# A change to a kernel

A Trainium2 kernel in Tile. Each change is traced through the code before it is run; then its result is given, and at the end why.

## The inputs

From the reference program:

~~~python
D_MODEL = 1024
BATCH = 1
SEQ = 256
DEPTH = 2
HEAD_DIM = 64
MOBA_HEADS = D_MODEL // (2 * HEAD_DIM)
NSA_HEADS = D_MODEL // (2 * HEAD_DIM)
NSA_KV_GROUPS = 2
NSA_HPG = NSA_HEADS // NSA_KV_GROUPS
MOBA_BLOCK = 256
MOBA_TOPK = 3
CMP_LEN = 32
CMP_STRIDE = 16
SLC_BLOCK = 64
SLC_TOPN = 16
WINDOW = 512
Q_CHUNK = 128
RMS_EPS = 1e-6
NEG = -1e9
FORCE_BONUS = 1e4
MOBA_W = MOBA_HEADS * HEAD_DIM
NSA_W = NSA_HEADS * HEAD_DIM
KV_W = NSA_KV_GROUPS * HEAD_DIM
SPLITS = [MOBA_W] * 4 + [NSA_W] + [KV_W] * 6 + [3 * NSA_HEADS] + [NSA_W]
D_IN = sum(SPLITS)
kernel_name = "hybrid_moba_nsa_sandwich_adaln"
_drawn_inputs = setup_inputs
def setup_inputs(seed: int = 0) -> dict:
    key = jax.random.key(seed)
    ks = jax.random.split(key, 16)
    L, D, dh = DEPTH, D_MODEL, HEAD_DIM
    nrm = lambda k, shape, s: jax.random.normal(k, shape, jnp.float32) * s
    return {
        "x": nrm(ks[0], (BATCH, SEQ, D), 1.0),
        "c": nrm(ks[1], (BATCH, D), 1.0),
        "w_ada": nrm(ks[2], (L, D, 3 * D), D ** -0.5),
        "b_ada": nrm(ks[3], (L, 3 * D), 0.01),
        "g_pre": 1.0 + nrm(ks[4], (L, D), 0.1),
        "g_post": 1.0 + nrm(ks[5], (L, D), 0.1),
        "w_in": nrm(ks[6], (L, D, D_IN), D ** -0.5),
        "w_out": nrm(ks[7], (L, D, D), D ** -0.5),
        "pe_k": nrm(ks[8], (L, CMP_LEN, dh), 0.1),
        "pe_v": nrm(ks[9], (L, CMP_LEN, dh), 0.1),
        "w_ck1": nrm(ks[10], (L, CMP_LEN * dh, dh), (CMP_LEN * dh) ** -0.5),
        "w_ck2": nrm(ks[11], (L, dh, dh), dh ** -0.5),
        "w_cv1": nrm(ks[12], (L, CMP_LEN * dh, dh), (CMP_LEN * dh) ** -0.5),
        "w_cv2": nrm(ks[13], (L, dh, dh), dh ** -0.5),
    }
def setup_inputs(seed=0):
    import zlib
    import numpy as np
    out = dict(_drawn_inputs(seed))
    spreads = {}
    factors = {'b_ada': 3.149, 'pe_k': 8.0}
    for name, (base, spread) in spreads.items():
        noise = np.random.default_rng([zlib.crc32(name.encode()), seed]).standard_normal(out[name].shape)
        drawn = base * np.exp(spread * noise) if base else spread * noise
        out[name] = __import__('jax').numpy.asarray(drawn.astype(out[name].dtype))
    for name, factor in factors.items():
        out[name] = (out[name] * factor).astype(out[name].dtype)
    return out
~~~

## The kernel

This version passes the check below. Parts that the changes do not touch are left out, as marked.

~~~python
import numpy as np
import concourse.bacc as bacc
import concourse.bass as bass
import concourse.tile as tile
from concourse import mybir
from concourse.bass_utils import run_bass_kernel_spmd
from concourse.masks import make_identity
F32 = mybir.dt.float32
F32R = mybir.dt.float32r
BF16 = mybir.dt.bfloat16
AF = mybir.ActivationFunctionType
OP = mybir.AluOpType
AX = mybir.AxisListType
PSUM = bass.MemoryType.PSUM
P = 128
S = 256
D = 1024
NT = S // P
KK = D // P
HD = 64
NH = 8
NG = 2
NBLK = 4
T_PAD = 16
# ... lines 25 to 28 left out
SLOPES = [2.0 ** (-(h + 1)) for h in range(NH)]
O_QM, O_KM, O_VM, O_ZM = 0, 512, 1024, 1536
O_QN = 2048
O_KC, O_VC, O_KS, O_VS, O_KW, O_VW = 2560, 2688, 2816, 2944, 3072, 3200
O_GL = 3328
O_ZN = 3352
D_IN = 3864
UNIT = 1024
STAGES = [(0, 1), (1, 1), (2, 2), (4, 2), (6, 2)]
HIGH_ENGINE = (1, 2, 2, 1, 1)
# ... lines 39 to 51 stand in the diff
    def __init__(self, tc, ins, out):
        self.tc = tc
        self.nc = tc.nc
        self.I = ins
        self.out = out
        self.depth = ins["w_ada"].shape[0]
# ... lines 58 to 64 stand in the diff
        self.n += 1
        return f"{base}_{self.n}"
    def tl(self, pool, shape, tag, dtype=F32, bufs=None):
        kw = {} if bufs is None else {"bufs": bufs}
        return pool.tile(shape, dtype, name=self.nm(tag), tag=tag, **kw)
    def constants(self):
        nc = self.nc
        cp = self.cp
        self.ident = cp.tile([P, P], F32, name="ident")
        make_identity(nc, self.ident)
        self.ones = cp.tile([P, 32], F32, name="ones")
        nc.vector.memset(self.ones, 1.0)
# ... lines 77 to 99 left out
        for qt in range(NT):
# ... lines 101 to 130 left out
        pc = self.tl(self.ps, [P, 512], "tr", bufs=2)
# ... lines 132 to 139 left out
    def load_mod_rows(self, l):
        self.rows = self.tl(self.mp, [40, P], "modrows")
        for n, a, b in (("b_ada", 0, 24), ("g_pre", 24, 32), ("g_post", 32, 40)):
            self.nc.sync.dma_start(self.rows[a:b, :],
                                   self.I[n][l].rearrange("(k p) -> k p", p=P))
    def mod_rows(self, bank=("tr", 2)):
        nc = self.nc
        pt = self.tl(self.ps, [P, 512], bank[0], bufs=bank[1])
        nc.tensor.transpose(pt[:, :40], self.rows, self.ident[:40, :40])
        mc = self.tl(self.mp, [P, 40], "modb", bufs=2)
        nc.vector.tensor_copy(mc, pt[:, :40])
        nc.vector.tensor_scalar_add(mc[:, 8:16], mc[:, 8:16], 1.0)
        self.mb = mc
        self.mod = self.tl(self.mp, [P, 24], "mod", bufs=2)
    def ada_loads(self, l, spec, slots=None):
        wv = self.I["w_ada"][l].rearrange("(k p) c -> p k c", p=P)
        nk = UNIT // (spec[0][2] * P)
        units = []
        for u in range(KK // nk):
            for part, k0, n in spec:
                if slots:
                    raw = slots[len(units)].rearrange("p (k c) -> p k c", k=nk)
                else:
                    raw = self.tl(self.rp, [P, nk, n * P], "raw")
                c0 = part * D + k0 * P
                self.nc.sync.dma_start(raw, wv[:, u * nk:(u + 1) * nk, c0:c0 + n * P])
                units.append(raw)
        return units
    def ada_on_pe(self, pm, spec, i, raw, done=0):
        n = spec[0][2]
        nk = UNIT // (n * P)
        turns = 4 // (n * len(spec))
        first = done // len(spec) * nk
        u, part = divmod(i, len(spec))
        for j in range(nk):
            k = u * nk + j
            for c in range(n):
                r = part * n + c if turns == 1 else part + 2 * (k % 2)
                self.nc.tensor.matmul(pm[32 * r:32 * r + 32, :P], self.csz[:, k, :],
                                      raw[:, j, c * P:(c + 1) * P],
                                      start=first <= k < first + turns,
                                      stop=k >= KK - turns and not done)
    def ada_on_dve(self, spec, units):
        nc = self.nc
        w = spec[0][2] * P
        nk = UNIT // w
        acc = self.tl(self.wp, [P, 512], "acc", bufs=2)
        for i, raw in enumerate(units):
            out = acc[:, (i % len(spec)) * w:(i % len(spec) + 1) * w]
            for j in range(nk):
                k = (i // len(spec)) * nk + j
                if k == 0:
                    nc.vector.tensor_scalar_mul(out, raw[:, j], self.cs[:, k:k + 1])
                else:
                    nc.vector.scalar_tensor_tensor(
                        out=out, in0=raw[:, j], scalar=self.cs[:, k:k + 1], in1=out,
                        op0=OP.mult, op1=OP.add)
        return acc
    def ada_sum(self, pm, acc, start=True):
        for j in range(4):
# ... lines 200 to 213 stand in the diff
        m = self.mod.rearrange("p (a k) -> p a k", k=KK)[box]
        at = lambda c: cols[:, c:c + parts * n].rearrange("p (a k) -> p a k", k=n)
        nc.vector.tensor_add(m, at(0), self.mb[:, :24].rearrange("p (a k) -> p a k", k=KK)[box])
        if n * parts < 4:
            nc.vector.tensor_add(m, m, at(2))
        for part, k0, n in spec:
            if part:
                c = part * 8 + k0
# ... lines 222 to 236 stand in the diff
            self.nc.tensor.matmul(pw[:, :P], self.ident, self.ident, start=True, stop=True)
    def gate_rows(self):
        nc = self.nc
        pt = self.tl(self.ps, [P, 512], "tr", bufs=2)
        nc.tensor.transpose(pt[:KK, :P], self.mod[:, 16:24], self.ident)
        row = self.tl(self.mp, [KK, P], "grow")
        nc.scalar.copy(row, pt[:KK, :P])
        dr = self.dp.tile([KK, P], F32, name=self.nm("gdram"), tag="gdram")
        nc.sync.dma_start(dr, row)
        G = self.tl(self.mp, [P, D], "modG")
        nc.sync.dma_start(G, dr.rearrange("k p -> (k p)").unsqueeze(0).broadcast_to([P, D]))
        return G
# ... lines 249 to 257 left out
    def xhat_square(self, t, pool, tag):
        h = self.tl(pool, [P, D], tag)
        ssq = self.tl(self.sp, [P, 2], "ssq")
        for half in range(2):
            cs = slice(half * 512, (half + 1) * 512)
            self.square(h[:, cs], self.x[t][:, cs], ssq[:, half:half + 1])
        return h, ssq
# ... lines 265 to 269 left out
    def hnorm(self, t):
# ... lines 271 to 274 left out
        ts = slice(t * P, (t + 1) * P)
# ... lines 276 to 293 left out
        raw = self.tl(self.rp, [P, UNIT], "raw")
# ... lines 295 to 301 left out
    def split_hi(self, unit, tags=None, eng=None):
        raw, nk, n = unit
        hi = self.tl(self.mp if tags else self.hp, [P, UNIT], tags[0] if tags else "hi", F32R)
# ... lines 305 to 309 left out
    def split_lo(self, unit, hi, tags=None):
        raw, nk, n = unit
        lo = self.tl(self.mp if tags else self.hp, [P, UNIT], tags[1] if tags else "lo", F32R)
# ... lines 313 to 315 left out
    def split(self, unit, tags=None):
        return self.split_lo(unit, self.split_hi(unit, tags), tags)
    def load_split(self, pieces, nk, n, tags=None):
        return self.split(self.load(pieces, nk, n), tags)
    def weights(self, w, cols, tags=()):
        n = sum(b - a for a, b in cols)
        step = UNIT // n
        wv = w.rearrange("(k p) c -> p k c", p=P)
        parts = []
        for k0 in range(0, KK, step):
            nk = min(step, KK - k0)
            hv, lv = self.load_split([wv[:, k0:k0 + nk, a:b] for a, b in cols], nk, n,
                                     tags[k0 // step] if k0 // step < len(tags) else None)
            parts += [(hv[:, j], lv[:, j]) for j in range(nk)]
        return parts
    def mm3(self, out, aH, aL, bH, bL, first, last):
        nc = self.nc
        nc.tensor.matmul(out, aL, bH, start=first, stop=False)
        nc.tensor.matmul(out, aH, bL, start=False, stop=False)
        nc.tensor.matmul(out, aH, bH, start=False, stop=last)
    def tok_mm(self, t, parts, evac):
        n = parts[0][0].shape[-1]
        pj = self.tl(self.ps, [P, 512], "pj", bufs=3)
        ts = slice(t * P, (t + 1) * P)
        for k in range(KK):
# ... lines 341 to 360 stand in the diff
        for i, n in enumerate(("pe_k", "pe_v")):
            nc.sync.dma_start(pe[16 * i:16 * i + 16, :],
                              self.I[n][l].rearrange("(m r) d -> m (r d)", r=2))
        ppe = self.tl(self.ps, [P, 512], "tr", bufs=2)
        nc.tensor.transpose(ppe[:, :32], pe, self.ident[:32, :32])
        R = self.cmpR = self.tl(self.mp, [P, 2, 8, 34], "cmpR")
        for i in range(2):
            src = pj[:, i * S:(i + 1) * S].rearrange("p (a m r) -> p a m r", m=8, r=2)
            for g in range(NG):
                for r in range(2):
                    o = R[r * HD:(r + 1) * HD, i, :, g * 16:(g + 1) * 16].rearrange("p m a -> p a m")
                    s = src[g * HD:(g + 1) * HD, :, :, r]
                    if (g + r) % 2:
                        nc.scalar.copy(o, s)
                    else:
# ... lines 376 to 382 stand in the diff
        w1v = []
        for n in ("w_ck1", "w_cv1"):
# ... lines 385 to 391 stand in the diff
        ph = self.tl(self.ps, [P, 512], "sc", bufs=2)
        for m in range(16):
            for i in range(2):
                nc.tensor.matmul(ph[i * HD:(i + 1) * HD, :33], w1v[i][:, m, :],
                                 R[:, i, m % 8, m // 8:m // 8 + 33],
                                 start=(m == 0), stop=(m == 15))
        hid = self.tl(sp, [P, 32], "hid", bufs=1)
        pb = self.tl(sp, [P, 1], "pbias", bufs=1)
        nc.vector.tensor_copy(pb, ph[:, 32:33])
        nc.vector.tensor_scalar_add(hid, ph[:, :32], pb)
        u = self.tl(sp, [P, 32], "gu", bufs=1)
        nc.vector.tensor_mul(u, hid, hid)
        nc.vector.tensor_scalar(u, u, 0.044715, 1.0, op0=OP.mult, op1=OP.add)
        nc.vector.tensor_mul(u, u, hid)
        nc.scalar.activation(u, u, AF.Tanh, scale=0.7978845608028654)
# ... lines 407 to 415 stand in the diff
        nc.vector.tensor_copy(self.kbd[0:HD, :, 0:16],
                              pk[0:HD, :32].rearrange("p (g t) -> p g t", g=NG))
        nc.vector.tensor_copy(self.kbd[HD:P, :, 16:32],
                              pk[HD:P, :32].rearrange("p (g t) -> p g t", g=NG))
# ... lines 420 to 442 stand in the diff
        nc.vector.tensor_reduce(mx, s, axis=AX.X, op=OP.max)
        nc.vector.tensor_tensor(s, s, mx.unsqueeze(2).broadcast_to([P, n, T_PAD]), op=OP.subtract)
        nc.scalar.activation(sv, sv, AF.Exp)
        sm = self.tl(self.sp, [P, n], "csm", bufs=1)
        nc.vector.tensor_reduce(sm, s, axis=AX.X, op=OP.add)
        nc.vector.reciprocal(sm, sm)
        nc.vector.tensor_mul(sm, sm, self.valid.rearrange("p q h -> p (q h)"))
        nc.vector.tensor_mul(sm.rearrange("p (q h) -> p q h", q=NT),
# ... lines 451 to 456 stand in the diff
                                sv[:, qt * P:(qt + 1) * P], self.ident)
        self.pct = self.tl(self.mp, [P, S], "pct")
        nc.scalar.copy(self.pct, pt[:, :S])
    def softmax(self, sc, h, spans, w):
        nc = self.nc
        n = len(spans)
        s = self.tl(self.wp, [P, 512], "S")
        mn = self.tl(self.sp, [P, n], "mn")
        sm = self.tl(self.sp, [P, n], "sm")
        for i, (a, b) in enumerate(spans):
            nc.vector.tensor_tensor_reduce(
                out=s[:, a:b], in0=sc[:, a:b], in1=self.bias[:, h, S - (b - a):S],
                scale=-1.0, scalar=3.0e38, op0=OP.add, op1=OP.min, accum_out=mn[:, i:i + 1])
            nc.scalar.activation(s[:, a:b], s[:, a:b], AF.Exp, bias=mn[:, i:i + 1], scale=-1.0,
                                 accum_out=sm[:, i:i + 1])
        nc.vector.reciprocal(sm, sm)
# ... lines 473 to 541 stand in the diff
                o = av[j * HD:(j + 1) * HD, :]
                vc = slice(h * HD, (h + 1) * HD)
                if kt == 0:
                    nc.tensor.matmul(o[:, :S], self.vm[:, 0, vc], pts[j][:, :S],
                                     start=True, stop=False)
                else:
                    nc.tensor.matmul(o[:, P:S], self.vm[:, 1, vc], pts[j][:, S:],
                                     start=False, stop=True)
        self.gate_out(av, b)
    def gate_out(self, av, blk):
        nc = self.nc
        y = self.tl(self.mp, [P, S], "ytmp", bufs=1)
        nc.vector.scalar_tensor_tensor(out=y, in0=av[:, :S], scalar=0.5,
                                       in1=self.z[blk // 4][:, blk % 4, :],
                                       op0=OP.mult, op1=OP.mult)
        nc.scalar.copy(self.yH[:, blk, :], y)
        nc.vector.tensor_sub(self.yL[:, blk, :], y, self.yH[:, blk, :].bitcast(F32))
    def out_weights(self, l, i):
        w = self.I["w_out"][l].rearrange("(k p) c -> p k c", p=P)
        k0 = (4, 0)[i]
        for c in range(4):
# ... lines 563 to 588 stand in the diff
        y = self.tl(self.tp, [P, D], "wide")
        part = None
        for i, (cs, po) in enumerate(pos):
            ssq = self.tl(self.sp, [P, 1], f"ssq{i}")
            junk = self.tl(self.wp, [P, 512], "S")
            self.square(junk[:, :po.shape[-1]], po, ssq)
            if i == len(pos) - 1:
                r = self.rstd(part, ssq)
            elif i:
# ... lines 598 to 607 left out
    def ev_a(self, t, pj):
# ... lines 609 to 613 left out
    def ev_v(self, a, b):
        return lambda t, pj: self.nc.scalar.copy(self.vm[:, t, a:b], pj)
    def ev_k(self, pj):
        nc = self.nc
        self.kH = self.tl(self.tp, [P, NG, 2, S], "wide", F32R)
        self.kL = self.tl(self.tp, [P, NG, 2, S], "wide", F32R)
# ... lines 620 to 645 left out
    def ev_q(self, dst, i, scale=0.125):
        return lambda pj: self.nc.scalar.activation(
            dst[:, 2 * i:2 * i + 2].rearrange("p b q -> p (b q)"), pj, AF.Copy, scale=scale)
    def ev_z(self, side, i):
        nc = self.nc
        def f(pj):
            o = self.z[side][:, 2 * i:2 * i + 2].rearrange("p b q -> p (b q)")
            nc.scalar.activation(o, pj, AF.Tanh, scale=0.5)
            nc.vector.scalar_tensor_tensor(out=o, in0=o, scalar=1.0, in1=pj,
                                           op0=OP.add, op1=OP.mult)
        return f
    def start_layer(self):
        self.hH = self.tl(self.mp, [P, KK, S], "hH", F32R)
        self.hL = self.tl(self.mp, [P, KK, S], "hL", F32R)
        self.vsw = self.tl(self.mp, [P, NT, 256], "vsw")
        self.gate = self.tl(self.mp, [P, NT, 24], "gate")
    def alloc_q(self):
        self.qn = self.tl(self.mp, [P, NBLK, S], "modG")
        self.qs = [self.tl(self.mp, [P, NBLK, S], f"qs{j}", F32R) for j in range(2)]
    COLS_A = [(O_VS, O_VS + 128), (O_VW, O_GL + 24)]
    VM0 = 232
    COLS_A0 = COLS_A + [(O_VM, O_VM + VM0)]
    COLS_C = [(O_KC, O_KC + 256)]
    COLS_K = [(O_KS, O_KS + 128), (O_KW, O_KW + 128)]
    def first_layer_start(self):
# ... lines 671 to 675 left out
        spec = [[(0, k, n), (1, k, n)] for k, n in STAGES]
        def loads(s):
            k, n = STAGES[s]
            slots = []
            while len(slots) < 2 * n:
                tag, m = tags.pop(0)
                t = self.tl(self.mp, [P, m, UNIT], tag)
                slots += [t[:, i] for i in range(m)]
            ada = self.ada_loads(l, spec[s], slots)
            ks = slice(k, k + n)
            cols = [self.COLS_A0, [(O_KC, O_KS + 128), (O_KW, O_KW + 128)],
                    [(O_QN, O_QN + 512)], [(O_ZN, O_ZN + 256)]]
            return ada, [self.load([wv[:, ks, a:b] for a, b in c], n, sum(b - a for a, b in c))
                         for c in cols]
        self.load_mod_rows(0)
        ua, uw = loads(0)
        self.warm(WARM[0])
# ... lines 693 to 699 stand in the diff
        pm = self.tl(self.ps, [P, 512], "av", bufs=1)
        def xt(t, q):
            pt = self.tl(self.ps, [P, 512], "tr", bufs=2)
            for j in range(4):
                k = q * 4 + j
                nc.tensor.transpose(pt[:, j * P:(j + 1) * P], xh[t][:, k * P:(k + 1) * P],
                                    self.ident)
            o = xT[q][:, :, t * P:(t + 1) * P]
            pv = pt.rearrange("p (j c) -> p j c", j=4)
            if q:
                nc.scalar.copy(o, pv)
# ... lines 711 to 730 left out
        def project_cols(ks, w, b):
            dst = banks[b // 2]
            w = w[1 + b // 4]
            bs = slice(b % 4 * P, (b % 4 + 1) * P)
# ... lines 735 to 738 left out
        for s, (k0, n) in enumerate(STAGES):
# ... lines 740 to 749 left out
            if s + 1 < len(STAGES):
                ua, uw = loads(s + 1)
                on_dve = ON_VECTOR[s]
                if on_dve:
                    acc = self.ada_on_dve(spec[s + 1], ua[:on_dve])
# ... lines 755 to 759 left out
            for b in range(10):
                if s + 1 < len(STAGES):
                    if b == 0:
                        pm = self.tl(self.ps, [P, 512], "tr", bufs=2)
# ... lines 764 to 766 left out
                    if ADA_AT[s][1] == b:
                        if on_dve:
                            self.ada_sum(pm, acc, False)
                        ev = self.ada_rows(pm)
                    if ADA_AT[s][2] == b:
                        self.ada_cols(spec[s + 1], ev)
                project_cols(ks, w, b)
        return pA, pC, pK, pQ, banks[4]
    def first_layer_rest(self, pA, pC, pK, pQ, pZ):
        nc = self.nc
        self.tables()
        for t in range(NT):
            self.ev_a(t, pA[t][:, :280])
            nc.scalar.copy(self.vm[:, t, :self.VM0], pA[t][:, 280:])
        self.ev_k(pK)
        self.compress_in(0, pC)
        self.alloc_q()
# ... lines 784 to 885 stand in the diff
            self.constants()
            self.load_x_c()
# ... lines 888 to 896 stand in the diff
    for name in NAMES:
        a = np.ascontiguousarray(inputs[name])
        key = f"in_{name}_dram"
        arrays[key] = a
        aps[name] = nc.dram_tensor(key, a.shape, mybir.dt.from_np(a.dtype),
                                   kind="ExternalInput").ap()
    out = nc.dram_tensor("out_0_dram", tuple(inputs["x"].shape), F32,
                         kind="ExternalOutput").ap()
# ... lines 905 to 908 left out
~~~

## The check

Each version is built for the chip and then run in the instruction-level simulator with its race detector on. The run must end, and the outputs must be finite and agree with the reference within bounds. A version can fail by a data race, a semaphore race, a deadlock, NaN or inf, wrong values, a read of memory that it has not written, or a refusal by the build. The simulator fills memory that was never written with NaN and refuses most reads of bytes that still belong to an earlier tile. Tile gives a tile its slot at its first write; tiles of one tag take their slots in the order in which the code first writes them, while other ready work may be reordered; a deadlock over slots is found when the kernel is built. The race detector takes semaphore waits and drains, with what follows from them, as order. Queue order serves between TensorE's matmuls and transposes, except in the row-tile case below; on another engine it does not order a compute instruction's write after an earlier compute instruction's read, whatever the distance. It also counts as data races, when nothing orders them, two engines on one PSUM bank and 32-partition quadrant, reads included; two matmuls from different row tiles of one tiling mode into one bank and quadrant; and two Pool instructions in which different Q7 cores both read or both write the same 16 partitions, the cores being counted from each operand's start partition. A wait on an engine's compute instruction covers its earlier compute instructions. Most reads of SBUF or PSUM bytes last written under another tensor's name are refused, padding included.

## Change 1, to the kernel above

~~~diff
--- before.py
+++ after.py
@@ -39,13 +39,21 @@
 ON_VECTOR = (0, 0, 2, 2)
 ADA_AT = [((1, 1), 2, 3), ((0, 0, 2, 2), 2, 3), ((6, 6), 6, 6), ((2, 5), 5, 6)]
 WARM = (1, 13, 6)
-PLAN = """
-0zn1 0cmp0 0cmp1 0vm0 0nsa0 0nsa3 0km0 0km1 0nsa2 0nsa1 0zm0 0wo0 0gate0 0qm0 0gate1 0gate2
-0qm1 0moba1 0next0 0next1:p 0moba0:s 0zm1:d 0next2 0moba2 0moba3:v 0next3 0wo1 0next4 0out0
-0post0 1h0 0out1 0post1 1V00:d 1h1 1V10 0na 1A0 1V01:d 1C:d 1V11 1A1 1K:d 1Q0 1Q1 1cmp0
-1cmp1 1zn1 1nsa2 1zn0 1nsa0:s 1qm0 1nsa1:t 1qm1 1gate0 1km1:d 1km0 1zm0 1nsa3:v 1moba0:tv
-1moba1:tv 1gate1 1zm1 1moba2 1moba3:s 1gate2 1wo0 1wo1 1out0 1post0 1out1 1post1
-""".split()
+PLANS = ["""
+c0 nS00 zn1.0 nS01 c1 g0 zn1.1 nT00 c2 nS10 vm.0 nT01 c3 vm.1 nS11 km0.0 c4 nT10 nS20 km0.1 nV0 g1
+nT11 qm0.0 nS21 nV1 G qm0.1 nT20 nS30 zm0.0 nT21 nS31 zm0.1 nV2 x0 x1 km1.0 nT30 mS0 km1.1 nT31 x2
+qm1.0 nV3 mT0 mS1 qm1.1 mV0 x3 zm1.0 mT1 mS2 zm1.1 mV1 x4 out0.0 out0.1 mT2 mS3 out1.0 mV2 out1.1
+mT3 out1.2 mV3 out0.2 out0.3 post0
+out1.3 out1.4 out1.5 post1
+""", """
+h0 A.0 V0.0 V1.0 h1 A.1 V0.1 V1.1 K.0 K.1 Q0.0 Q0.1 nS00 C.0 nS01 C.1 nT00 Q1.0 nT01 c0 nS10 Q1.1
+c1 nS11 zn0.0 c2 nT10 zn0.1 c3 nT11 nS20 qm0.0 c4 qm0.1 nV0 nS21 km0.0 nV1 nT20 nS30 km0.1 nT21 g0
+zn1.0 nS31 zn1.1 nV2 nT30 mS0 zm0.0 nT31 g1 zm0.1 nV3 mT0 mS1 G qm1.0 mV0 qm1.1 mT1 km1.0 mV1
+km1.1 mS2 zm1.0 mS3 zm1.1 mT2 out0.0 out0.1 mV2 mT3 out1.0 out1.1 mV3 out1.2 out0.2 out0.3 post0
+out1.3 out1.4 out1.5 post1
+"""]
+AHEAD = 4
+ON_DVE = {"1V0", "1V1"}
 NAMES = ["x", "c", "w_ada", "b_ada", "g_pre", "g_post", "w_in", "w_out",
          "pe_k", "pe_v", "w_ck1", "w_ck2", "w_cv1", "w_cv2"]
 class Trunk:
@@ -58,7 +66,8 @@
         self.n = 0
         self.how = ""
         self.used = set()
-        self.parts, self.pv, self.z = {}, {}, [None, None]
+        self.parts, self.z = {}, [None, None]
+        self.w, self.acc, self.prob, self.pts, self.po = {}, {}, {}, {}, {}
     def pool(self, name, bufs=1, **kw):
         return self.stack.enter_context(self.tc.tile_pool(name=name, bufs=bufs, **kw))
     def nm(self, base):
@@ -200,14 +209,15 @@
             self.nc.tensor.matmul(pm[32 * j:32 * j + 32, :P], self.ones,
                                   acc[:, j * P:(j + 1) * P], start=start, stop=True)
     def ada_rows(self, pm):
-        ev = self.tl(self.wp, [P, P], "accr", bufs=2)
+        ev = self.tl(self.wp, [P, P], "accr", bufs=1)
         self.nc.scalar.copy(ev, pm[:, :P])
         return ev
     def ada_cols(self, spec, ev):
-        nc = self.nc
         pc = self.tl(self.ps, [P, 512], "tr", bufs=2)
-        nc.tensor.transpose(pc[:, :P], ev, self.ident)
-        cols = pc[:, :P].rearrange("p (j r) -> p j r", r=32)[:, :, 0]
+        self.nc.tensor.transpose(pc[:, :P], ev, self.ident)
+        self.ada_mod(spec, pc[:, :P].rearrange("p (j r) -> p j r", r=32)[:, :, 0])
+    def ada_mod(self, spec, cols):
+        nc = self.nc
         part, k0, n = spec[0]
         parts = len(spec)
         box = (slice(None), slice(part, part + parts), slice(k0, k0 + n))
@@ -222,15 +232,15 @@
                 gc = 24 + 8 * (part - 1) + k0
                 nc.vector.tensor_mul(self.mod[:, c:c + n], self.mod[:, c:c + n],
                                      self.mb[:, gc:gc + n])
-    def ada(self, l, spec, on_pe):
-        units = self.ada_loads(l, spec)
-        pm = self.tl(self.ps, [P, 512], "tr", bufs=2)
-        if on_pe:
-            for i, raw in enumerate(units):
-                self.ada_on_pe(pm, spec, i, raw)
-        else:
-            self.ada_sum(pm, self.ada_on_dve(spec, units))
-        self.ada_cols(spec, self.ada_rows(pm))
+    def ada_start(self, l, spec):
+        self.acc[spec[0]] = self.ada_on_dve(spec, self.ada_loads(l, spec))
+    def ada_end(self, spec):
+        acc = self.acc.pop(spec[0])
+        pc = self.tl(self.ps, [P, 512], "tr", bufs=2)
+        for j in range(4):
+            self.nc.tensor.matmul(pc[:, j:j + 1], acc[:, j * P:(j + 1) * P], self.ones[:, 0:1],
+                                  start=True, stop=True)
+        self.ada_mod(spec, pc[:, :4])
     def warm(self, n):
         pw = self.tl(self.ps, [P, 512], "av", bufs=1)
         for _ in range(n):
@@ -341,20 +351,16 @@
             hv, lv = parts[k]
             self.mm3(pj[:, :n], self.hH[:, k, ts], self.hL[:, k, ts], hv, lv, k == 0, k == KK - 1)
         evac(t, pj[:, :n])
-    def col_chunk(self, l, cols, evac, t=None):
-        if t in (None, 0):
-            self.chunk = (self.weights(self.I["w_in"][l], cols),
-                          self.tl(self.ps, [P, 512], "pj", bufs=3))
-        parts, pj = self.chunk
-        lo, hi = (0, S) if t is None else (t * P, (t + 1) * P)
-        for b in range(2):
-            bs = slice(b * P, (b + 1) * P)
-            for k in range(KK):
-                hv, lv = parts[k]
-                self.mm3(pj[:, b * S + lo:b * S + hi], hv[:, bs], lv[:, bs],
-                         self.hH[:, k, lo:hi], self.hL[:, k, lo:hi], k == 0, k == KK - 1)
-        if hi == S:
-            evac(pj)
+    def col_piece(self, parts, b, evac):
+        if b == 0:
+            self.pj = self.tl(self.ps, [P, 512], "pj", bufs=3)
+        bs = slice(b * P, (b + 1) * P)
+        for k in range(KK):
+            hv, lv = parts[k]
+            self.mm3(self.pj[:, b * S:(b + 1) * S], hv[:, bs], lv[:, bs],
+                     self.hH[:, k], self.hL[:, k], k == 0, k == KK - 1)
+        if b == 1:
+            evac(self.pj)
     def compress_in(self, l, pj):
         nc = self.nc
         pe = self.tl(self.mp, [2 * 16, P], "pe")
@@ -376,7 +382,7 @@
                         nc.vector.tensor_copy(o, s)
             nc.vector.tensor_copy(R[:, i, :, 32:34].rearrange("p m c -> p c m"),
                                   ppe[:, i * 16:i * 16 + 16].rearrange("p (c m) -> p c m", c=2))
-    def compress_out(self, l):
+    def cmp0(self, l):
         nc = self.nc
         sp = self.sp
         R = self.cmpR
@@ -385,7 +391,7 @@
             w1 = self.tl(self.rp, [P, 16, HD], "raw")
             nc.sync.dma_start(w1, self.I[n][l].rearrange("(m p) c -> p m c", p=P))
             w1v.append(w1)
-        w2 = self.tl(self.mp, [P, P], "w2")
+        w2 = self.w2 = self.tl(self.mp, [P, P], "w2")
         nc.sync.dma_start(w2[0:HD, 0:HD], self.I["w_ck2"][l])
         nc.sync.dma_start(w2[0:HD, HD:P], self.I["w_ck2"][l])
         nc.sync.dma_start(w2[HD:P, 0:HD], self.I["w_cv2"][l])
@@ -407,9 +413,13 @@
         nc.vector.tensor_scalar(u, u, 1.0, 0.5, op0=OP.add, op1=OP.mult)
         gel = self.tl(sp, [P, NG, 16], "gelu", bufs=1)
         nc.vector.tensor_mul(gel.rearrange("p g t -> p (g t)"), u, hid)
-        grep = self.tl(sp, [P, NG, 4, 16], "gelr", bufs=1)
+        self.gel = gel
+        grep = self.grep = self.tl(sp, [P, NG, 4, 16], "gelr", bufs=1)
         for g in range(NG):
             nc.vector.tensor_copy(grep[HD:P, g], gel[HD:P, g:g + 1, :].broadcast_to([HD, 4, 16]))
+    def cmp1(self):
+        nc = self.nc
+        w2, gel, grep = self.w2, self.gel, self.grep
         pk = self.tl(self.ps, [P, 512], "tr", bufs=2)
         nc.tensor.matmul(pk[:, :32], w2[0:HD, :], gel[0:HD].rearrange("p g t -> p (g t)"),
                          start=True, stop=True)
@@ -420,23 +430,26 @@
         pv = self.tl(self.ps, [P, 512], "tr", bufs=2)
         nc.tensor.matmul(pv[:, :HD], grep[HD:P].rearrange("p g j t -> p (g j t)"),
                          w2[HD:P, 0:HD], start=True, stop=True)
-        self.vx = self.tl(self.mp, [P, NH, HD], "vx")
+        self.vx = self.tl(self.mp, [P, NH, HD], "cmpR")
         nc.vector.tensor_tensor(
             self.vx, pv[:, :HD].unsqueeze(1).broadcast_to([P, NH, HD]),
             self.hmask.unsqueeze(2).broadcast_to([P, NH, HD]), op=OP.mult)
-    def cmp_attn(self):
+    def cmp2(self):
         nc = self.nc
         pt = self.tl(self.ps, [P, 512], "tr", bufs=2)
         for b in range(NBLK):
             nc.tensor.matmul(pt[b * 32:b * 32 + 32, :S], self.kbd[:, b // 2, :],
                              self.qn[:, b, :], start=True, stop=True)
-        st = self.tl(self.wp, [P, 512], "S")
-        nc.scalar.copy(st[:, :S], pt[:, :S])
+        self.cst = self.tl(self.wp, [P, S], "S")
+        nc.scalar.copy(self.cst, pt[:, :S])
+    def cmp3(self):
+        nc = self.nc
+        st = self.cst
         sc = self.tl(self.ps, [P, 512], "sc", bufs=2)
         for qt in range(NT):
             nc.tensor.transpose(sc[:, qt * P:(qt + 1) * P], st[:, qt * P:(qt + 1) * P], self.ident)
         n = NT * NH
-        s = self.tl(self.wp, [P, n, T_PAD], "S")
+        s = self.cpr = self.tl(self.wp, [P, n, T_PAD], "S")
         sv = s.rearrange("p n t -> p (n t)")
         nc.vector.tensor_add(sv, sc[:, :n * T_PAD], self.cbias.rearrange("p q h t -> p (q h t)"))
         mx = self.tl(self.sp, [P, n], "cmx", bufs=1)
@@ -451,6 +464,9 @@
                              sm.rearrange("p (q h) -> p q h", q=NT),
                              self.gate.rearrange("p q (h i) -> p q h i", i=3)[:, :, :, 0])
         nc.vector.tensor_mul(s, s, sm.unsqueeze(2).broadcast_to([P, n, T_PAD]))
+    def cmp4(self):
+        nc = self.nc
+        sv = self.cpr.rearrange("p n t -> p (n t)")
         pt = self.tl(self.ps, [P, 512], "tr", bufs=2)
         for qt in range(NT):
             nc.tensor.transpose(pt[:, qt * P:(qt + 1) * P],
@@ -473,69 +489,75 @@
         if w is not None:
             nc.vector.tensor_mul(sm, sm, w)
         for i, (a, b) in enumerate(spans):
-            if b - a > P and "v" not in self.how or "s" in self.how:
+            if b - a > P:
                 nc.scalar.activation(s[:, a:b], s[:, a:b], AF.Copy, scale=sm[:, i:i + 1])
             else:
                 nc.vector.tensor_scalar_mul(s[:, a:b], s[:, a:b], sm[:, i:i + 1])
         return s
-    def transposed(self, blocks, alt):
+    def transposed(self, blocks):
         nc = self.nc
         pt = self.tl(self.ps, [P, 512], "tr", bufs=2)
         for i, blk in enumerate(blocks):
             nc.tensor.transpose(pt[:, i * P:(i + 1) * P], blk, self.ident)
         ps = self.tl(self.pp, [P, 3 * P], "PT")
-        if alt and "t" in self.how:
-            nc.vector.tensor_copy(ps, pt[:, :3 * P])
-        else:
-            nc.scalar.copy(ps, pt[:, :3 * P])
+        nc.scalar.copy(ps, pt[:, :3 * P])
         return ps
-    def nsa_block(self, b):
+    def nsa_scores(self, b, j):
+        nc = self.nc
+        g, h = b // 2, 2 * b + j
+        self.prob[b, j] = []
+        for qt in range(NT):
+            nk = (qt + 1) * P
+            sc = self.tl(self.ps, [P, 512], "sc", bufs=2)
+            o = sc[:, :2 * nk].rearrange("p (i k) -> p i k", i=2)
+            q = self.qs[j][:, b, qt * P:(qt + 1) * P]
+            nc.tensor.matmul(o, q, self.kL[:, g, :, :nk], start=True, stop=False)
+            nc.tensor.matmul(o, q, self.kH[:, g, :, :nk], start=False, stop=True)
+            self.prob[b, j].append(self.softmax(sc, h, [(0, nk), (nk, 2 * nk)],
+                                                self.gate[:, qt, 3 * h + 1:3 * h + 3]))
+    def nsa_turn(self, b, j):
+        s0, s1 = self.prob.pop((b, j))
+        self.pts[b, j] = [self.transposed([s0[:, i * P:(i + 1) * P], s1[:, i * S:i * S + P],
+                                           s1[:, i * S + P:(i + 1) * S]]) for i in range(2)]
+    def nsa_values(self, b):
         nc = self.nc
         g = b // 2
+        pts = [self.pts.pop((b, j)) for j in range(2)]
         av = self.tl(self.ps, [P, 512], "av", bufs=1)
-        pts = []
+        o = [av[j * HD:(j + 1) * HD, :] for j in range(2)]
         for j in range(2):
-            h = 2 * b + j
-            s01 = []
-            for qt in range(NT):
-                nk = (qt + 1) * P
-                sc = self.tl(self.ps, [P, 512], "sc", bufs=2)
-                o = sc[:, :2 * nk].rearrange("p (i k) -> p i k", i=2)
-                q = self.qs[j][:, b, qt * P:(qt + 1) * P]
-                nc.tensor.matmul(o, q, self.kL[:, g, :, :nk], start=True, stop=False)
-                nc.tensor.matmul(o, q, self.kH[:, g, :, :nk], start=False, stop=True)
-                s01.append(self.softmax(sc, h, [(0, nk), (nk, 2 * nk)],
-                                        self.gate[:, qt, 3 * h + 1:3 * h + 3]))
-            pts.append([self.transposed([s01[0][:, i * P:(i + 1) * P],
-                                         s01[1][:, i * S:i * S + P],
-                                         s01[1][:, i * S + P:(i + 1) * S]], i)
-                        for i in range(2)])
+            nc.tensor.matmul(o[j][:, :S], self.vx[:, 2 * b + j, :], self.pct,
+                             start=True, stop=False)
+        for kt in range(2):
+            for i in range(2):
+                vc = slice(i * P + g * HD, i * P + (g + 1) * HD)
+                for j in range(2):
+                    if kt == 0:
+                        nc.tensor.matmul(o[j][:, :S], self.vsw[:, 0, vc], pts[j][i][:, :S],
+                                         start=False, stop=False)
+                    else:
+                        nc.tensor.matmul(o[j][:, P:S], self.vsw[:, 1, vc], pts[j][i][:, S:],
+                                         start=False, stop=(i == 1))
+        self.gate_out(av, 4 + b)
+    def moba_scores(self, b):
+        nc = self.nc
+        rows = [slice(j * HD, (j + 1) * HD) for j in range(2)]
+        sc = [self.tl(self.ps, [P, 512], "sc", bufs=2) for _ in range(2)]
         for j in range(2):
-            h = 2 * b + j
-            nc.tensor.matmul(av[j * HD:(j + 1) * HD, :S], self.vx[:, h, :], self.pct,
-                             start=True, stop=False)
-        for i in range(2):
-            for j in range(2):
-                o = av[j * HD:(j + 1) * HD, :]
-                vc = slice(i * P + g * HD, i * P + (g + 1) * HD)
-                nc.tensor.matmul(o[:, :S], self.vsw[:, 0, vc], pts[j][i][:, :S],
-                                 start=False, stop=False)
-                nc.tensor.matmul(o[:, P:S], self.vsw[:, 1, vc], pts[j][i][:, S:],
-                                 start=False, stop=(i == 1))
-        self.gate_out(av, 4 + b)
-    def moba_block(self, b):
-        nc = self.nc
+            nc.tensor.matmul(sc[j][:, 0:P], self.qm[rows[j], b, 0:P], self.km[rows[j], b, 0:P],
+                             start=True, stop=True)
+        for j in range(2):
+            nc.tensor.matmul(sc[j][:, P:3 * P], self.qm[rows[j], b, P:S], self.km[rows[j], b, :],
+                             start=True, stop=True)
+        self.prob[b] = [self.softmax(sc[j], 2 * b + j, [(0, P), (P, 3 * P)], None)
+                        for j in range(2)]
+    def moba_turn(self, b):
+        self.pts[b] = [self.transposed([s[:, i * P:(i + 1) * P] for i in range(3)])
+                       for s in self.prob.pop(b)]
+    def moba_values(self, b):
+        nc = self.nc
+        pts = self.pts.pop(b)
         av = self.tl(self.ps, [P, 512], "av", bufs=1)
-        pts = []
-        for j in range(2):
-            rows = slice(j * HD, (j + 1) * HD)
-            sc = self.tl(self.ps, [P, 512], "sc", bufs=2)
-            nc.tensor.matmul(sc[:, 0:P], self.qm[rows, b, 0:P], self.km[rows, b, 0:P],
-                             start=True, stop=True)
-            nc.tensor.matmul(sc[:, P:3 * P], self.qm[rows, b, P:S], self.km[rows, b, :],
-                             start=True, stop=True)
-            s = self.softmax(sc, 2 * b + j, [(0, P), (P, 3 * P)], None)
-            pts.append(self.transposed([s[:, i * P:(i + 1) * P] for i in range(3)], j))
         for kt in range(2):
             for j in range(2):
                 h = 2 * b + j
@@ -563,26 +585,25 @@
             hv, lv = self.load_split([w[:, k0:k0 + 4, c * 256:c * 256 + 256]], 4, 256)
             for j in range(4):
                 self.parts[c, k0 + j] = (hv[:, j], lv[:, j])
-    def out_mm(self, t):
+    OUT = (((0, 512, (4, 5, 6, 7)), (512, D, (4, 5, 6, 7)),
+            (0, 512, (0, 1, 2, 3)), (512, D, (0, 1, 2, 3))),
+           ((0, 512, (4, 5, 6, 7)), (512, 768, (4, 5, 6, 7)), (768, D, (4, 5, 6, 7)),
+            (0, 512, (0, 1, 2, 3)), (512, 768, (0, 1, 2, 3)), (768, D, (0, 1, 2, 3))))
+    def out_piece(self, t, i):
+        a, b, ks = self.OUT[t][i]
         ts = slice(t * P, (t + 1) * P)
-        ks = ((4, 5, 6, 7), (0, 1, 2, 3))
-        if t:
-            cuts = [(0, 512), (512, 768), (768, D)]
-            order = [(i, k4) for i in range(len(cuts)) for k4 in ks]
-        else:
-            cuts = [(0, 512), (512, D)]
-            order = [(i, k4) for k4 in ks for i in range(len(cuts))]
-        pos = [self.tl(self.ps, [P, 512], tag, bufs=n)
-               for tag, n in (("pj", 3), ("pj", 3), ("sc", 2))[:len(cuts)]]
-        for i, k4 in order:
-            a, b = cuts[i]
+        if ks[0] == 4:
+            tag, n = (("av", 1), ("sc", 2))[i - 1] if t and i else ("pj", 3)
+            self.po[t, a] = self.tl(self.ps, [P, 512], tag, bufs=n)
+        po = self.po[t, a]
+        for k in ks:
             for c in range(a // 256, b // 256):
-                for k in k4:
-                    hv, lv = self.parts[c, k]
-                    self.mm3(pos[i][:, c * 256 - a:c * 256 - a + 256], self.yH[:, k, ts],
-                             self.yL[:, k, ts], hv, lv, k == 4 and c * 256 == a,
-                             k == 3 and c * 256 + 256 == b)
-        return [(slice(a, b), po[:, :b - a]) for (a, b), po in zip(cuts, pos)]
+                hv, lv = self.parts[c, k]
+                self.mm3(po[:, c * 256 - a:c * 256 - a + 256], self.yH[:, k, ts],
+                         self.yL[:, k, ts], hv, lv, k == 4 and c * 256 == a,
+                         k == 3 and c * 256 + 256 == b)
+    def pos(self, t):
+        return [(slice(a, b), self.po[t, a][:, :b - a]) for a, b, ks in self.OUT[t] if ks[0] == 4]
     def post(self, l, t, pos, G):
         nc = self.nc
         ts = slice(t * P, (t + 1) * P)
@@ -693,7 +714,7 @@
         self.silu_c()
         self.warm(WARM[1])
         xT = [self.tl(self.tp, [P, 4, S], "wide") for _ in range(2)]
-        sq = [self.xhat_square(t, self.mp, ("z", "modG")[t]) for t in range(NT)]
+        sq = [self.xhat_square(t, self.mp, ("z1", "modG")[t]) for t in range(NT)]
         xh = [self.xhat_scale(t, h, self.rstd(ssq[:, 0:1], ssq[:, 1:2]))
               for t, (h, ssq) in enumerate(sq)]
         self.start_layer()
@@ -784,102 +805,136 @@
         for i in range(2):
             self.ev_qn(i)(pQ[i])
         self.first("zn", 0)
-        self.z[1] = self.tl(self.mp, [P, 4, S], "z")
+        self.z[1] = self.tl(self.mp, [P, 4, S], "z1")
         self.ev_z(1, 0)(pZ)
-    def chunk_qm(self, l, i):
-        self.col_chunk(l, [(O_QM + 256 * i, O_QM + 256 * i + 256)], self.ev_q(self.qm, i))
-    def chunk_km(self, l, i):
-        self.col_chunk(l, [(O_KM + 256 * i, O_KM + 256 * i + 256)], self.ev_q(self.km, i, 1.0))
-    def chunk_z(self, l, side, i):
-        o = (O_ZM, O_ZN)[side] + 256 * i
-        self.col_chunk(l, [(o, o + 256)], self.ev_z(side, i))
-    def vm_parts(self, l, a, b):
-        return self.weights(self.I["w_in"][l], [(O_VM + a, O_VM + b)])
     def first(self, name, l):
         fresh = (name, l) not in self.used
         self.used.add((name, l))
         return fresh
-    def step(self, token):
-        l, (name, _, how) = int(token[0]), token[1:].partition(":")
-        kind, i = name.rstrip("0123456789"), name.lstrip("abcdefghijklmnopqrstuvwxyzACKQV")
-        i = int(i or 0)
-        self.how = how
-        if kind == "zn":
-            if self.first("zn", l):
-                self.z[1] = self.tl(self.mp, [P, 4, S], "z")
-            self.chunk_z(l, 1, i)
-        elif kind == "zm":
-            if self.first("zm", l):
-                self.z[0] = self.tl(self.mp, [P, 4, S], "z")
-            self.chunk_z(l, 0, i)
-        elif kind == "vm":
-            p = self.vm_parts(l, self.VM0, 512)
-            for t in range(NT):
-                self.tok_mm(t, p, self.ev_v(self.VM0, 512))
-        elif kind in ("qm", "km"):
+    def load_chunk(self, l, c):
+        self.how = "d" if f"{l}{c}" in ON_DVE else ""
+        w = self.I["w_in"][l]
+        i = int(c[-1]) if c[-1].isdigit() else 0
+        o = {"qm": O_QM, "km": O_KM, "zm": O_ZM, "zn": O_ZN, "Q0": O_QN, "Q1": O_QN,
+             "V0": O_VM, "V1": O_VM}.get(c[:2])
+        if c == "vm":
+            self.w[c] = self.weights(w, [(O_VM + self.VM0, O_VM + 512)])
+        elif c == "A":
+            self.w[c] = self.weights(w, self.COLS_A, (("qm", "km"), ("qs0", "qs1")))
+        elif c in ("C", "K"):
+            self.w[c] = self.weights(w, self.COLS_C if c == "C" else self.COLS_K)
+        elif c[:3] == "out":
+            self.out_weights(l, i)
+        else:
+            self.w[c] = self.weights(w, [(o + 256 * i, o + 256 * i + 256)])
+        self.how = ""
+    def piece(self, l, c, i):
+        if c[:3] == "out":
+            return self.out_piece(int(c[3]), i)
+        n = int(c[-1]) if c[-1].isdigit() else 0
+        w = self.w[c]
+        if c == "vm":
+            self.tok_mm(i, w, self.ev_v(self.VM0, 512))
+        elif c == "A":
+            self.tok_mm(i, w, self.ev_a)
+        elif c[0] == "V":
+            if self.first("vm", l):
+                self.vm = self.tl(self.mp, [P, NT, 512], "vm")
+            self.tok_mm(i, w, self.ev_v(256 * n, 256 * n + 256))
+        elif c[:2] in ("zn", "zm"):
+            side = c[1] == "n"
+            if self.first(c[:2], l):
+                self.z[side] = self.tl(self.mp, [P, 4, S], f"z{side:d}")
+            self.col_piece(w, i, self.ev_z(side, n))
+        elif c[:2] in ("qm", "km"):
             if self.first("qm", l):
                 self.qm = self.tl(self.mp, [P, NBLK, S], "qm")
                 self.km = self.tl(self.mp, [P, NBLK, S], "km")
-            (self.chunk_qm if kind == "qm" else self.chunk_km)(l, i)
-        elif kind == "cmp":
-            (self.cmp_attn if i else lambda: self.compress_out(l))()
-        elif kind in ("nsa", "moba"):
+            ev = self.ev_q(self.qm, n) if c[0] == "q" else self.ev_q(self.km, n, 1.0)
+            self.col_piece(w, i, ev)
+        elif c == "C":
+            self.col_piece(w, i, lambda pj: self.compress_in(l, pj))
+        elif c == "K":
+            self.col_piece(w, i, self.ev_k)
+        else:
+            if self.first("qs", l):
+                self.alloc_q()
+            self.col_piece(w, i, self.ev_qn(n))
+    def step(self, l, token):
+        kind, i = token.rstrip("0123456789"), token.lstrip("abcdefghijklmnopqrstuvwxyzGSTV")
+        n = [int(d) for d in i]
+        if kind == "c":
+            (lambda: self.cmp0(l), self.cmp1, self.cmp2, self.cmp3, self.cmp4)[n[0]]()
+        elif kind in ("nS", "nT", "nV", "mS", "mT", "mV"):
             if self.first("y", l):
                 self.yH = self.tl(self.mp, [P, KK, S], "yH", F32R)
                 self.yL = self.tl(self.mp, [P, KK, S], "yL", F32R)
-            (self.nsa_block if kind == "nsa" else self.moba_block)(i)
-        elif kind == "gate":
-            if i < 2:
-                self.ada(l, [(2, 4 * i, 4)], "p" in how)
+            {"nS": self.nsa_scores, "nT": self.nsa_turn, "nV": self.nsa_values,
+             "mS": self.moba_scores, "mT": self.moba_turn, "mV": self.moba_values}[kind](*n)
+        elif kind == "g":
+            self.ada_end(self.spec(token))
+        elif kind == "x" and n[0] == 0:
+            self.mod_rows()
+        elif kind == "x":
+            self.ada_end(self.spec(token))
+        elif kind == "G":
+            self.G = self.gate_rows()
+        elif kind == "post":
+            self.post(l, n[0], self.pos(n[0]), self.G)
+        elif kind == "h":
+            if n[0] == 0:
+                self.start_layer()
+            self.hnorm(n[0])
+    def spec(self, token):
+        i = int(token[1:])
+        return [(2, 4 * i, 4)] if token[0] == "g" else [((i - 1) // 2, 4 * ((i - 1) % 2), 4)]
+    def plan(self):
+        steps = [(l, t) for l, p in enumerate(PLANS) for t in p.split()]
+        pieces = [i for i, (_, t) in enumerate(steps) if "." in t]
+        loads = {}
+        seen = set()
+        for at, i in enumerate(pieces):
+            l, t = steps[i]
+            c = t.split(".")[0]
+            if c == "out1":
+                c = "out0"
+            if c == "out0":
+                c = "out0" if int(t.split(".")[1]) < (2, 3)[int(t[3])] else "out1"
+            if (l, c) not in seen:
+                seen.add((l, c))
+                loads.setdefault(pieces[max(0, at - AHEAD)], []).append((l, c))
+        adas = [i for i, (_, t) in enumerate(steps) if t[0] in "gx" and t != "x0"]
+        for at, i in enumerate(adas):
+            before = adas[at - 1] + 1 if at else 0
+            loads.setdefault(before, []).append(steps[i])
+        rows = [i for i, (_, t) in enumerate(steps) if t == "x0"][0]
+        loads.setdefault(rows - 20, []).append((0, "rows"))
+        return steps, loads
+    def after_start(self):
+        steps, loads = self.plan()
+        for i, (l, t) in enumerate(steps):
+            for ll, c in loads.get(i, ()):
+                if c == "rows":
+                    self.load_mod_rows(1)
+                elif c[0] in "gx":
+                    self.ada_start(ll + (c[0] == "x"), self.spec(c))
+                else:
+                    self.load_chunk(ll, c)
+            if "." in t:
+                c, p = t.split(".")
+                self.piece(l, c, int(p))
             else:
-                self.G = self.gate_rows()
-        elif kind == "next":
-            if i == 0:
-                self.load_mod_rows(l + 1)
-                self.mod_rows()
-            else:
-                self.ada(l + 1, [((i - 1) // 2, 4 * ((i - 1) % 2), 4)], "p" in how)
-        elif kind == "wo":
-            self.out_weights(l, i)
-        elif kind == "na":
-            self.next_a = self.weights(self.I["w_in"][l + 1], self.COLS_A,
-                                       (("qm", "km"), ("qs0", "qs1")))
-        elif kind == "out":
-            self.pos = self.out_mm(i)
-        elif kind == "post":
-            self.post(l, i, self.pos, self.G)
-        elif kind == "h":
-            if i == 0:
-                self.start_layer()
-            self.hnorm(i)
-        elif kind == "A":
-            self.tok_mm(i, self.next_a, self.ev_a)
-        elif kind == "V":
-            i, t = divmod(i, 10)
-            if self.first("vm", l):
-                self.vm = self.tl(self.mp, [P, NT, 512], "vm")
-            if t == 0:
-                self.pv[i] = self.vm_parts(l, 256 * i, 256 * i + 256)
-            self.tok_mm(t, self.pv[i], self.ev_v(256 * i, 256 * i + 256))
-        elif kind == "C":
-            self.col_chunk(l, self.COLS_C, lambda pj: self.compress_in(l, pj),
-                           i if name[1:] else None)
-        elif kind == "K":
-            self.col_chunk(l, self.COLS_K, self.ev_k)
-        elif kind == "Q":
-            if self.first("qs", l):
-                self.alloc_q()
-            self.col_chunk(l, [(O_QN + 256 * i, O_QN + 256 * i + 256)], self.ev_qn(i))
+                self.step(l, t)
     def run(self):
         from contextlib import ExitStack
         with ExitStack() as self.stack:
             self.cp = self.pool("const")
-            self.rp = self.pool("raw", bufs=8)
+            self.rp = self.pool("raw", bufs=5)
             self.hp = self.pool("split", bufs=8)
             self.mp = self.pool("main", bufs=1)
             self.tp = self.pool("wide", bufs=2)
-            self.wp = self.pool("work", bufs=3)
-            self.pp = self.pool("probT", bufs=3)
+            self.wp = self.pool("work", bufs=6)
+            self.pp = self.pool("probT", bufs=5)
             self.sp = self.pool("small", bufs=4)
             self.dp = self.pool("dram", bufs=2, space=bass.MemoryType.DRAM)
             self.ps = self.pool("psum", bufs=1, space=PSUM)
@@ -888,9 +943,9 @@
             self.vm = self.tl(self.mp, [P, NT, 512], "vm")
             with self.tc.manual_schedule():
                 started = self.first_layer_start()
-            self.first_layer_rest(*started)
-            for token in PLAN:
-                self.step(token)
+            with self.tc.manual_schedule(engines={mybir.EngineType.PE}):
+                self.first_layer_rest(*started)
+                self.after_start()
 def kernel(**inputs):
     nc = bacc.Bacc("TRN2", target_bir_lowering=False, num_devices=1)
     arrays, aps = {}, {}
~~~

### Trace

1. Hunks in order.
- `PLAN` becomes `PLANS`, with `AHEAD = 4` and `ON_DVE`: the order of pieces and loads.
- `__init__`: dictionaries `w, acc, prob, pts, po`.
- `accr` goes 2 to 1 buffers. `ada` splits into `ada_start` (tags raw, acc) and `ada_end` (tag tr, four N=1 matmuls).
- `col_chunk` becomes `col_piece`: tag pj, 256 columns per half.
- Compression splits into `cmp0` to `cmp4`. `vx` moves to tag `cmpR`; `cst` and `cpr` use tag S.
- Attention splits into scores (sc), turn (tr, PT) and values (av).
- `out_mm` becomes `out_piece`: tags pj, av, sc.
- Tag `z` becomes `z0`/`z1`. `raw` 8 to 5, `work` 3 to 6, `probT` 3 to 5.
- `manual_schedule(engines={PE})` covers everything after the first stage, so TensorE keeps code order.

2. Loads by `plan()`. Layer 0 pieces start zn1.0, zn1.1, vm.0, vm.1, km0.0. Entries at 0, 2 and 4 all map to `max(0, at - 4) = 0`: zn1 takes 2 hi slots, vm (280 columns, step 3) takes 3, km0 takes 2, so 7 of 8. qm0 (entry 6) loads before vm.0, when zn1 is finished: 7 again. At the end `out0` maps four tiles with k 4 to 7 and `out1` four with k 0 to 3. out1 loads before out0.1, after zm1.1, so 8 of 8. Layer 1's A takes 2 hp slots, with its other two units in qm/km and qs0/qs1, and can reuse those out0 frees after out1.2. The split slots close.

3. Key mapping for out. For out1.2, `int("2") < (2, 3)[1]` gives out0; for out1.3 it gives out1. `OUT[1][3]` reads k 0 to 3, which out1 holds. Correct.

4. Ada. `adas` is g0, g1, x1 to x4, then layer 1's g0, g1. Each starts right after the previous ends, so at most one `acc` waits. x4 gives (1, 4, 4) at w_ada[0 + 1]; the following g0 has ll = 1 and also reads w_ada[1]. `x0` swaps `mb` and `mod` after G has read layer 0's `mod`. `ada_end` computes the sum over partitions as acc.T @ ones into column j; the four groups use different columns and nothing accumulates later, so cleared bits do no harm.

5. Does `vx` under `cmpR` overlap a live tile? cmpR is [P, 2, 8, 34], 2176 bytes; vx is 2048. The last cmpR read is in `cmp0`, vx is first written in `cmp1`, and layer 1's cmpR is written in C.1, after nV3 of layer 0. Closed. qn and G share modG: c2 precedes G in both layers, and layer 1's Q0 follows post1.

6. Values before reads. Layer 0: zn1.1 precedes nV2; km0 and qm0 precede mS0; km1.1 and qm1.1 precede mS2; zm0.1 precedes mV0; zm1.1 precedes mV2. Layer 1: zn0.1 precedes nV0, zn1.1 precedes nV2, and km1.1 precedes mS2. yH blocks 4 to 7 are complete by nV3, before out0.0. Blocks 0 to 3 are complete only at mV3, just before out0.2.

7. Space per partition: raw -12 KiB, S +6, PT +3, z0 +4, vx -2, accr -0.5. The sum is about -1.5 KiB. The slot tags at lines 671 to 675 are left out; that remains unjudged.

8. PSUM: pj 3, tr 2, sc 2, av 1, which is 8 banks. S tiles: each `nS` holds two until its `nT`. For nS20, nT10, nS21, nT11 the pending tiles stay within 6. PT: nV takes four tiles of 5; nT11 then nV1 frees four before nT20. In moba, mT0 gives two and mV0 frees two. No shortage is found.

9. Does the single `av` slot serve `out_piece` and the values steps? The lines are `tag, n = (("av", 1), ("sc", 2))[i - 1] if t and i else ("pj", 3)` and, in `moba_values`, `av = self.tl(self.ps, [P, 512], "av", bufs=1)`. The order in layer 0 is `out1.0 mV2 out1.1 mT3 out1.2 mV3 out0.2 out0.3 post0 out1.3 out1.4 out1.5 post1`.
- mV2 writes av and `gate_out` reads it; it is then releasable.
- out1.1 has t = 1, i = 1, a = 512, ks = (4, 5, 6, 7). `ks[0] == 4` allocates, and index i - 1 = 0 gives `("av", 1)`. Its first matmul takes the one av slot.
- out1.2 has i = 2 and takes one sc bank. mS3 has finished its sc use and is read out by softmax, so this is free.
- mV3 then wants av for its first matmul.

10. Can the out1.1 tile be released before mV3? It is kept as `self.po[1, 512]`. out1.4 writes it again with ks (0, 1, 2, 3), and post1 reads it through `self.pos(1)`. Both stand after mV3. The release depends on all accessors, so it needs out1.4 and post1.

11. Could reordering rescue it? TensorE is held in code order, so out1.4 cannot go ahead of mV3. Even without that, out1.4 reads `self.yH[:, 3, ts]`, which `gate_out(av, 3)` inside mV3 writes. The cycle is: mV3 waits for the av slot, the slot waits for out1.4 and post1, and out1.4 waits for mV3's yH block 3. First writes within a tag follow code order, so mV3 cannot take the slot before out1.1 either. A second slot does not exist: bufs is 1 in both calls.

12. Layer 1 repeats it: `mV2 mT3 out1.0 out1.1 mV3`. The old plan had `out_mm(1)` on pj, pj, sc after every block, with no av use, so the cycle is new. In pj, out0.0, out0.1 and out1.0 fill three slots; the next pj request, in layer 1, comes after both posts.

13. Weighing. Scores, compression and loads trace correctly, and the hidden lines can only matter for space. The av cycle is certain on every schedule and is a slot deadlock, which the build finds before any simulated value or race appears. The forecast is a deadlock at mV3 of layer 0.

Verdict before the run: it deadlocks (chance of passing: 3 in 100).

### Result

The version deadlocked.

~~~text
DeadlockException: Deadlock detected!
Tile av_459_2414 (needed by I-2415, InstMatmult from kernel.py::567) is waiting for a slot of tag 'av' of pool 'psum' (bufs=1); all of that tag's slots are held by av_453_2376.
Tile hi_486_2550 (needed by I-2551, InstTensorCopy from kernel.py::318) is waiting for a slot of tag 'hi' of pool 'split' (bufs=8); all of that tag's slots are held by hi_426_2257, hi_429_2263, hi_432_2269, hi_435_2275, hi_468_2464, hi_477_2508, hi_480_2514, hi_483_2544.
Tile raw_531_2852 (needed by I-2853, InstDMACopy from kernel.py::309) is waiting for a slot of tag 'raw' of pool 'raw' (bufs=5); all of that tag's slots are held by raw_485_2548, raw_509_2688, raw_512_2695, raw_523_2788, raw_526_2794.
If the tiles on a line above must be live at the same time, raise bufs= for their tag or give some of them another tag.
  line 960, in kernel: with tile.TileContext(nc) as tc:
~~~

## Trying a fix

Steps 9 to 12 found it: av_453_2376 is out1.1's tile, av_459_2414 is mV3's; the hi and raw waits follow. Both out1 extras fit sc, idle after mS3. Layer 1 hides a similar cycle: nT11 before nV0 needs eight PT tiles of five, blocking both tr slots.

~~~diff
--- before.py
+++ after.py
@@ -48,5 +48,5 @@
 """, """
 h0 A.0 V0.0 V1.0 h1 A.1 V0.1 V1.1 K.0 K.1 Q0.0 Q0.1 nS00 C.0 nS01 C.1 nT00 Q1.0 nT01 c0 nS10 Q1.1
-c1 nS11 zn0.0 c2 nT10 zn0.1 c3 nT11 nS20 qm0.0 c4 qm0.1 nV0 nS21 km0.0 nV1 nT20 nS30 km0.1 nT21 g0
+c1 nS11 zn0.0 c2 nT10 zn0.1 c3 nS20 qm0.0 c4 qm0.1 nV0 nT11 nS21 km0.0 nV1 nT20 nS30 km0.1 nT21 g0
 zn1.0 nS31 zn1.1 nV2 nT30 mS0 zm0.0 nT31 g1 zm0.1 nV3 mT0 mS1 G qm1.0 mV0 qm1.1 mT1 km1.0 mV1
 km1.1 mS2 zm1.0 mS3 zm1.1 mT2 out0.0 out0.1 mV2 mT3 out1.0 out1.1 mV3 out1.2 out0.2 out0.3 post0
@@ -594,5 +594,5 @@
         ts = slice(t * P, (t + 1) * P)
         if ks[0] == 4:
-            tag, n = (("av", 1), ("sc", 2))[i - 1] if t and i else ("pj", 3)
+            tag, n = ("sc", 2) if t and i else ("pj", 3)
             self.po[t, a] = self.tl(self.ps, [P, 512], tag, bufs=n)
         po = self.po[t, a]
~~~

mV3 gets av back after mV2, and no scores request sc until layer 1, after post1. With nT11 behind nV0, one tr slot waits on PT and c4 takes the other, as layer 0's order already allows. S peaks at six or fewer, split slots at eight, and no space is added. The left-out lines and races in later code, which the deadlock hid, remain the risk. Chance of passing: 77 in 100.

The patched version passed the check.

The first run's message confirms that `av` was the fault, and the patch cures it for the check; nothing was run on a chip. The move of nT11 was not tested alone, so the layer 1 cycle is unproven. The forecast errs in "as layer 0's order already allows": there c4 precedes nT10. Given up are out1.1's use of `av` and nT11's early turn. In code order both layers still ask for six PT tiles of five before nV0, so the sixth waits for nV0.

## Why change 1 failed

The deciding rule, that a slot is released only after all accessors of its tile, comes from Tile's release behaviour. Before the change `out_mm(1)` took pj, pj and sc after every block, so no values step waited behind an unfinished output tile.

The same rule applies to PT in layer 1: each blocked evacuation keeps its tr slot, two of them fill that tag, and TensorE in code order cannot pass the next transpose to reach nV0. No run showed that cycle alone.

On a chip. The build stops while the instructions are being ordered, so no program exists and nothing reaches a chip.

The trace in hindsight. Steps 9 to 11 decided it, and the message confirms the tile pair in layer 0. The layer 1 repeat in step 12 was not run; the patched version has neither.

Step 2 is false in "A takes 2 hp slots, with its other two units in": `COLS_A` is 128 + 152 = 280 columns, so the step is 3 and there are 3 units, two in named tags and one in hp. The eight `hi` holders fit: likely four of out1, one of A, two of V0, one of V1.

Step 8 is false in "No shortage is found", and with step 2 this makes step 13 false in "Scores, compression and loads trace correctly". Layer 0's sixth PT tile only waits, since no step before nV0 needs more than the tr slot left. In layer 1 the shortage was a missed likely deadlock, not run alone.

Step 7 left lines 671 to 675 open; the patched version, which adds no space, passed.

To carry over. When an accumulation is split into pieces placed between other steps, list for its PSUM tag every first write between the first piece and the last reader. If the tag has no spare slot, the slots deadlock where one of those steps feeds a later piece, or stands ahead of a later piece on an engine kept in code order. Count each layer's plan separately, and count the PSUM tiles whose evacuation waits for a slot.
